# A change to a kernel

A Trainium2 kernel in raw Bass. Each change is traced through the code before it is run; then its result is given, and at the end why.

## The inputs

From the reference program:

~~~python
D_MODEL = 1024
BATCH = 1
SEQ = 512
DEPTH = 2
DEC_BATCH = 8
DEC_SEQ = 16
PAST_LEN = 256
CHUNK = 64
Q_BLOCK = 128
N_A = DEPTH // 2
N_B = DEPTH - N_A
SB_HEADS = 16
SB_HEAD_DIM = D_MODEL // SB_HEADS
SB_WIDTH = SB_HEADS * SB_HEAD_DIM
DA_HEADS = 8
DA_HEAD_DIM = D_MODEL // (2 * DA_HEADS)
DA_V_DIM = 2 * DA_HEAD_DIM
DA_WIDTH = DA_HEADS * DA_V_DIM
DA_QK_WIDTH = DA_HEADS * 2 * DA_HEAD_DIM
ROT_DIM = DA_HEAD_DIM // 4
ROPE_THETA = 500000.0
NORM_EPS = 1e-6
MASK_VALUE = -1e30
kernel_name = "yoco_stickbreak_diffattn_stream_step"
_drawn_inputs = setup_inputs
def setup_inputs(seed: int = 0) -> dict:
    key = jax.random.key(seed)
    ks = jax.random.split(key, 32)
    f32 = jnp.float32
    D = D_MODEL
    sd = D ** -0.5
    def nrm(k, shape, s=1.0):
        return jax.random.normal(k, shape, f32) * s
    def gain(k, shape):
        return 1.0 + 0.05 * jax.random.normal(k, shape, f32)
    return {
        "x_prompt": nrm(ks[0], (BATCH, SEQ, D)),
        "x_sample": nrm(ks[1], (DEC_BATCH, DEC_SEQ, D)),
        "c_prompt": nrm(ks[2], (BATCH, D)),
        "c_sample": nrm(ks[3], (DEC_BATCH, D)),
        "cache_a_k": nrm(ks[4], (N_A, DEC_BATCH, PAST_LEN, SB_HEADS, SB_HEAD_DIM)),
        "cache_a_v": nrm(ks[5], (N_A, DEC_BATCH, PAST_LEN, SB_HEADS, SB_HEAD_DIM)),
        "cache_b_k": nrm(ks[6], (DEC_BATCH, PAST_LEN, DA_HEADS, 2, DA_HEAD_DIM)),
        "cache_b_v": nrm(ks[7], (DEC_BATCH, PAST_LEN, DA_HEADS, DA_V_DIM)),
        "ln_pre_a": gain(ks[8], (N_A, D)),
        "ln_post_a": gain(ks[9], (N_A, D)),
        "mod_w_a": nrm(ks[10], (N_A, D, 3 * D), sd),
        "mod_b_a": nrm(ks[11], (N_A, 3 * D), 0.02),
        "w_in_a": nrm(ks[12], (N_A, D, 4 * SB_WIDTH), sd),
        "w_out_a": nrm(ks[13], (N_A, SB_WIDTH, D), SB_WIDTH ** -0.5),
        "ln_kv": gain(ks[14], (D,)),
        "mod_w_kv": nrm(ks[15], (D, 2 * D), sd),
        "mod_b_kv": nrm(ks[16], (2 * D,), 0.02),
        "w_kv_b": nrm(ks[17], (D, DA_QK_WIDTH + DA_WIDTH), sd),
        "ln_pre_b": gain(ks[18], (N_B, D)),
        "ln_post_b": gain(ks[19], (N_B, D)),
        "mod_w_b": nrm(ks[20], (N_B, D, 3 * D), sd),
        "mod_b_b": nrm(ks[21], (N_B, 3 * D), 0.02),
        "w_in_b": nrm(ks[22], (N_B, D, DA_QK_WIDTH + DA_WIDTH), sd),
        "w_out_b": nrm(ks[23], (N_B, DA_WIDTH, D), DA_WIDTH ** -0.5),
        "lambda_q1": nrm(ks[24], (N_B, DA_HEAD_DIM), 0.1),
        "lambda_k1": nrm(ks[25], (N_B, DA_HEAD_DIM), 0.1),
        "lambda_q2": nrm(ks[26], (N_B, DA_HEAD_DIM), 0.1),
        "lambda_k2": nrm(ks[27], (N_B, DA_HEAD_DIM), 0.1),
        "subln_b": gain(ks[28], (N_B, DA_V_DIM)),
    }
def setup_inputs(seed=0):
    import zlib
    import numpy as np
    out = dict(_drawn_inputs(seed))
    spreads = {}
    factors = {'mod_b_kv': 2.701, 'lambda_q1': 5.746, 'lambda_k1': 8.0}
    for name, (base, spread) in spreads.items():
        noise = np.random.default_rng([zlib.crc32(name.encode()), seed]).standard_normal(out[name].shape)
        drawn = base * np.exp(spread * noise) if base else spread * noise
        out[name] = __import__('jax').numpy.asarray(drawn.astype(out[name].dtype))
    for name, factor in factors.items():
        out[name] = (out[name] * factor).astype(out[name].dtype)
    return out
~~~

## The kernel

This version passes the check below. Parts that the changes do not touch are left out, as marked.

~~~python
import math
from contextlib import ExitStack
import numpy as np
import concourse.bass as bass
from concourse import mybir
from concourse.alu_op_type import AluOpType as ALU
F32 = mybir.dt.float32
BF16 = mybir.dt.bfloat16
F32R = mybir.dt.float32r
ACT = mybir.ActivationFunctionType
AX = mybir.AxisListType
P = 128
D = 1024
KT = D // P
SEQ = 512
NT = SEQ // P
NSEQ = 8
NEW = 16
TT = NT + 1
TOK = TT * P
PAST = 256
PK = PAST // P
KEYS = PAST + NEW
PAIRS = 8
HD = 64
NC = 512
ROWS = 1 + NSEQ
# ... lines 28 to 65 left out
def build(nc, i, o):
    ctx = ExitStack()
    with ctx:
# ... lines 69 to 78 left out
        X, RA, RB, RC, RD, KN = (region(20) for _ in range(6))
        WR, RH = region(16), region(5)
        def tok(r):
            return r.rearrange("p (t n) -> p t n", t=TT)
        def feat(r):
            return r.rearrange("p (k n) -> p k n", k=KT)
# ... lines 85 to 89 left out
        hhl = sb("h_parts", [P, 2, KT, TOK], F32R)
        whl = sb("w_parts", [P, 2, 2, 2 * NC], F32R)
        hhi, hlo = hhl[:, 0], hhl[:, 1]
        x = tok(X)
        wraw = [sub(WR, 4 * b, 2 * NC) for b in range(2)]
        mraw = [cut(WR, 8 + 4 * b, k=2, n=NC) for b in range(2)]
        G = [sb(f"gate_{l}", [P, 2, D]) for l in "ab"]
        modT = sb("modT", [P, 6, KT, ROWS])
        const = sb("const", [P, C_N])
        ident = const[:, C_ID:C_ID + P]
        maskf = cut(WR, 12, n=3 * P + NEW)
        maskb = sb("maskb", [P, 2 * P + NEW + P], BF16)
        mask_sb, mask_da = maskb[:, 0:P], maskb[:, P:2 * P]
        mask_new, identb = maskb[:, 2 * P:2 * P + NEW], maskb[:, 2 * P + NEW:]
        lnT = sb("lnT", [P, 3, KT])
        biasT = sb("biasT", [P, 6, KT])
# ... lines 106 to 114 left out
        first = [cut(r, 0, k=KT, n=NC) for r in (RA, RB, RC, RD)]
        cT, cin = cut(RH, 0, k=KT, r=32), cut(RH, 1, k=KT, r=ROWS)
        lamv = cut(RH, 1.5, a=4, d=HD)
        gvec = [[sub(X, 8 * l + 4 * b, D) for b in range(2)] for l in range(2)]
        def msum(m):
            return sub(RH, 3, NC) if m % 2 == 0 else sub(RC, 16, NC) if m < 4 else sub(X, 16, NC)
# ... lines 121 to 125 left out
        junk = [sub(RH, 2 * b, NC) for b in range(2)]
        qz = cut(WR, 8, b=2, h=2, n=NC)
        AT = cut(KN, 0, h=2, j=NT, q=NC)
        vst = cut(KN, 16, b=2, j=NT, n=P)
        beta, stay, ex = cut(X, 0, b=4, n=NC), cut(X, 8, b=4, n=NC), cut(X, 16, b=2, n=NC)
        pr, wT = cut(KN, 0, b=2, c=2, n=NC), cut(KN, 8, b=2, n=NC)
# ... lines 132 to 149 left out
        ps = [ctx.enter_context(nc.psum_tensor(f"bank{b}", [P, NC], F32)) for b in range(8)]
# ... lines 151 to 173 left out
        def piece(w, c, s):
            return w.rearrange("(k p) n -> p k n", p=P)[:, 2 * s:2 * s + 2, NC * c:NC * (c + 1)]
# ... lines 176 to 182 left out
        A0, YA, B0, YB = 0, 6, 8, 14
        dst_of = {"ak": knat, "av": v, "aq": qnat, "bk": kbn, "bv": vb, "bq": qbn}
        freed, count = {}, {"act": 0, "dve": 0}
        for ci, (kind, _, _) in enumerate(chunks):
            for t in range(TT):
                engines = ("act", "dve") if kind[0] == "y" else (("act", "dve")[t % 2],)
                freed[ci, t] = []
                for e in engines:
                    count[e] += 1
# ... lines 192 to 198 stand in the diff
            task_end.append(len(tasks))
# ... lines 200 to 206 stand in the diff
        s_maskb, s_silu_c, s_cz, s_lam, s_lamx, s_sub = (sem(n) for n in (
            "masks_cast", "silu_c", "c_zeroed", "lambda_dots", "lambda_exp", "subln_scaled"))
        s_gb, s_first = sem("gate_vectors_in"), [sem(f"first_in{n}") for n in range(4)]
        s_w, s_mw = [sem(f"weights_in{b}") for b in range(2)], [sem(f"mod_weights_in{b}") for b in range(2)]
        s_whi, s_wlo, s_wu = sem("w_high"), sem("w_low"), sem("w_slot_used")
        s_mu, s_macc, s_msum, s_mout, s_mdone = (sem(n) for n in (
            "mod_slot_used", "mod_first_summed", "mod_partial_read", "mod_out", "mod_read"))
        s_dve = sem("dve_chain")
# ... lines 215 to 219 left out
        s_hhi, s_hlo, s_hhs, s_hls = sem("h_high"), sem("h_low"), sem("h_high_samples"), sem("h_low_samples")
# ... lines 221 to 227 left out
        s_ghi, s_glo, s_g, s_gr = ([sem(f"g_{n}_{l}") for l in "ab"] for n in ("w_high", "w_low", "projected", "read"))
# ... lines 229 to 253 left out
        def wait_chunk_read(eng, ci):
            for t in (TT - 2, TT - 1):
                wait_read(eng, ci, t)
# ... lines 257 to 263 stand in the diff
        for st, groups, banks in STAGES:
            tr_of[st] = []
            for g, grp in enumerate(groups):
                affine = st in ("xa", "xb")
                engines = ["dve"] if (affine and grp[0] == "s") or st == "og" else ["act", "dve"] if st == "xb" \
                    else [("act", "dve")[g % 2]]
                tr_of[st].append((len(uses), grp))
                uses.append((engines, banks[g % len(banks)]))
        def tr_done(n, e):
            return sum(e in u for u, _ in uses[:n + 1])
        def wait_tr_read(eng, n):
            for e in uses[n][0]:
                eng.wait_ge({"act": s_trA, "dve": s_trV}[e], tr_done(n, e))
        def wait_group_read(eng, st, grp):
            wait_tr_read(eng, next(n for n, g in tr_of[st] if g == grp))
        def wait_stage_read(eng, st):
            n = tr_of[st][-1][0]
# ... lines 281 to 284 left out
            kind, k = grp
            return dst[:, k, 0:SEQ] if kind == "p" else dst[:, 4 * k:4 * k + 4, SEQ:TOK]
        def tr_bank(n, grp):
# ... lines 288 to 295 stand in the diff
        for idx in range(len(ALL)):
            beside.setdefault((A0 + 2, idx + 1) if idx < 7 else (A0 + 3, idx - 6), []).append(("ka", idx))
            beside.setdefault((YB - 2, idx // 2), []).append(("kb", idx))
        for idx in range(len(HALVES[0])):
            beside.setdefault((YA - 1, idx + 1), []).append(("q1a", idx))
            beside.setdefault((YB - 1, idx + 3), []).append(("q1b", idx))
        H_BASE = {"xa": 0, "ya": KT, "kv": 2 * KT, "b": 3 * KT, "yb": 4 * KT}
        h_src = {"xa": h32a, "ya": feat(RB), "kv": hkv32, "b": hb32, "yb": gT}
        def split_ready(eng, name, k):
            if name in ("xa", "kv"):
                st = "xa" if name == "xa" else "xb"
                wait_group_read(eng, st, ("p", k))
                wait_group_read(eng, st, ("s", k // 4))
            elif name == "ya":
                eng.wait_ge(s_gate, k + 1)
            elif name == "b":
                wait_slot_used(eng, SL * 11 + k // 2)
            else:
# ... lines 314 to 321 stand in the diff
        block = ctx.enter_context(nc.Block())
        @block.sync
        def _(sp):
            sp.dma_start(cin, i["cT"]).then_inc(s_c, 16)
            sp.dma_start(const[:, :], i["consts"]).then_inc(s_const, 16)
            sp.dma_start(first[0], i["mod_w_a"][0].rearrange("(k p) n -> p k n", p=P)[:, :, 0:NC]).then_inc(s_first[0], 16)
            sp.dma_start(x[:, 0:NT, :], i["x_prompt"].rearrange("b (t p) n -> p (b t) n", p=P)).then_inc(s_x, 16)
            sp.dma_start(x[:, NT, :], i["x_sample"].rearrange("s q n -> (s q) n")).then_inc(s_x, 16)
            sp.dma_start(maskf, i["masks"]).then_inc(s_mask, 16)
            sp.dma_start(lnT[:, :, :], i["lnT"]).then_inc(s_vec, 16)
# ... lines 332 to 348 stand in the diff
                sp.dma_start(gvec[l][0], bias[0, 2 * D:3 * D].partition_broadcast(P)).then_inc(s_gb, 16)
                sp.dma_start(gvec[l][1], ln[0].partition_broadcast(P)).then_inc(s_gb, 16)
            sp.wait_ge(s_maskb, 1)
            for n in range(SL * YA):
# ... lines 353 to 355 left out
                for b in range(2):
                    m = order[4 + 2 * ci + b]
                    sp.dma_start(mraw[b], piece(mods[m][1], mods[m][2], s)).then_inc(s_mw[b], 16)
                if 2 <= n + 2 < SL * YA:
                    load(n + 2)
            def gates(l, slots):
                def one(p, b):
                    sp.dma_start(wraw[b].rearrange("p (k n) -> p k n", k=KT), gcols[l][:, :, bass.ts(p, P)]).then_inc(s_gw[l][b], 16)
# ... lines 364 to 370 left out
            gates(0, SL * YA)
# ... lines 372 to 382 left out
            load(SL * YA)
            load(SL * YA + 1)
# ... lines 385 to 397 left out
            for n in range(SL * YA + 2, SL * B0 + 2):
# ... lines 399 to 415 left out
            def load_caches(first, b, out, key=True):
                s = first + b
# ... lines 418 to 424 left out
                if out:
                    rows_out(first + (b - 2), b)
# ... lines 427 to 442 left out
            sp.wait_ge(s_tr, tr_of["og"][-1][0] + 1)
# ... lines 444 to 453 left out
        def _(pool):
# ... lines 455 to 465 left out
            def stage_q(p, b, src, done, scores, per):
                pool.wait_ge(scores, p * per + (HEAD - per))
                for h in range(2):
                    rows = slice(HD * h, HD * (h + 1))
# ... lines 470 to 481 left out
            pool.wait_ge(s_mu, SL * YA)
# ... lines 483 to 485 left out
            wait_stage_read(pool, "q1a")
# ... lines 487 to 499 left out
            def residual(layer):
                pool.wait_ge(s_xr, 32 + 16 * layer)
                for t in range(TT):
                    pool.wait_ge(s_ys, layer * TT + t + 1)
                    nc.gpsimd.tensor_tensor(x[:, t, 0:NC], x[:, t, 0:NC], ysb[:, t, 0:NC], ALU.add).then_inc(s_x2p, 1)
# ... lines 505 to 526 left out
        def _(act):
# ... lines 528 to 531 left out
            nc.scalar.activation(cT[:, :, 0:ROWS], cin, ACT.Silu).then_inc(s_silu_c, 1)
            act.wait_ge(s_lam, 1)
            nc.scalar.activation(small[:, 2:4], small[:, 0:2], ACT.Exp).then_inc(s_lamx, 1)
            def square_sums(stage, dst, ready):
                for t in range(TT):
                    ready(t)
                    nc.scalar.activation(dst[:, t, :], x[:, t, :], ACT.Square,
                                         accum_out=ss[:, TT * stage + t:TT * stage + t + 1]).then_inc(s_ss, 1)
                act.wait_ge(s_var, stage + 1)
                nc.scalar.activation(ss[:, TT * stage:TT * (stage + 1)], ss[:, TT * stage:TT * (stage + 1)],
                                     ACT.Sqrt).then_inc(s_sqrt, 1)
                act.wait_ge(s_rstd, stage + 1)
                for t in NORM_ACT:
                    nc.scalar.activation(dst[:, t, :], x[:, t, :], ACT.Copy, scale=rstd[:, TT * stage + t:TT * stage + t + 1])\
                        .then_inc(s_xhA, 1)
            def w_high(n):
                if n >= SL * len(chunks):
                    return
                act.wait_ge(s_w[n % 2], 16 * (n // 2 + 1))
                if n >= 2:
                    wait_slot_used(act, n - 2)
                nc.scalar.activation(whl[:, n % 2, 0, :], wraw[n % 2], ACT.Copy).then_inc(s_whi, 1)
            def h_high(name, k):
                split_ready(act, name, k)
                n = h_columns(name)
                nc.scalar.activation(hhi[:, k, n], h_src[name][:, k, n], ACT.Copy).then_inc(s_hhi, 1)
# ... lines 558 to 560 left out
            def y_scale(layer, t):
                act.wait_ge(s_yr, layer * TT + t + 1)
                act.wait_ge(s_pjV, freed[(YA, YB)[layer], t][1][1])
                nc.scalar.activation(ysb[:, t, 0:NC], ysb[:, t, 0:NC], ACT.Copy, scale=yvar[:, 0, t:t + 1]).then_inc(s_ys, 1)
            def read(ci):
                kind, c = chunks[ci][0], chunks[ci][2]
                for t in range(TT):
                    for e, v_ in freed[ci, t]:
# ... lines 569 to 579 left out
                        else:
                            nc.scalar.activation(dst_of[kind][:, t, NC * (c % 2):NC * (c % 2 + 1)], ps[t][:, :],
                                                 ACT.Copy).then_inc(s_pjA, 1)
            def read_group(stage, idx, dst):
                n, grp = tr_of[stage][idx]
# ... lines 585 to 587 left out
            def stream(c0, c1, split=1, ahead=0):
                for n in range(SL * c0, SL * c1):
                    if SL * c0 + split <= n + 1 < SL * c1 + ahead:
                        w_high(n + 1)
                    for stage, idx in beside_slot(n):
                        read_group(stage, idx, tr_out[stage])
                    if n % SL == SL - 1:
                        read(n // SL)
                    if n // SL == 11:
                        for k in range(2 * (n % SL), 2 * (n % SL) + 2):
                            h_high("b", k)
            def affine(dst, k, bank, vs):
                nc.scalar.activation(dst, bank, ACT.Identity, bias=modT[:, vs, k, 0:1], scale=modT[:, vs + 1, k, 0:1])\
                    .then_inc(s_trA, 1)
            act.wait_ge(s_x, 32)
# ... lines 603 to 619 stand in the diff
            def g_high(l, p, b):
                act.wait_ge(s_gw[l][b], (p - b) * 8 + 16)
                act.wait_ge(s_g[l], p * 2 + (HEAD - 2))
# ... lines 623 to 626 left out
            wait_stage_read(act, "q2a")
            wait_chunk_read(act, 5)
            act.wait_ge(s_mdone, len(tasks))
# ... lines 630 to 695 left out
            w_high(SL * YA)
            act.wait_ge(s_gr[0], HEAD + 2 * PAIRS)
            for k in range(KT):
                nc.scalar.activation(gT[:, k, :], gT[:, k, :], ACT.Silu).then_inc(s_gact, 1)
                if k >= 1:
                    h_high("ya", k - 1)
            h_high("ya", KT - 1)
            stream(YA, B0, ahead=1)
# ... lines 704 to 707 left out
            w_high(SL * B0 + 1)
            modulate("xb", "kv", hkv32, 2)
            act.wait_ge(s_xs, 16 * TT)
            stream(B0, YB, 2)
# ... lines 712 to 729 left out
            def pair_b(p, b, more):
                for u in range(NT):
                    if u < NT - 1:
                        exps(p, u + 1)
                    elif more:
# ... lines 735 to 745 left out
            for idx in range(len(HALVES[1])):
# ... lines 747 to 764 left out
            def sample_b(s, b, more, tile=None, silus=()):
# ... lines 766 to 775 left out
                if tile is not None:
# ... lines 777 to 791 left out
            head_root(slice(0, NT * PAIRS), 1)
            act.wait_ge(s_gr[1], HEAD + 2 * PAIRS)
            w_high(SL * YB)
            sample_b(NSEQ - 1, 1, False, silus=(0, 1))
            silu(2)
            w_high(SL * YB + 1)
            silu(3)
            h_high("yb", 0)
            silu(4)
            h_high("yb", 1)
            for k in (5, 6, 7):
                silu(k)
            h_high("yb", 2)
            act.wait_ge(s_oin, 16)
            squares(NT)
            h_high("yb", 3)
            h_high("yb", 4)
            head_root(slice(NT * PAIRS, TT * PAIRS), 2)
            for k in (5, 6, 7):
                h_high("yb", k)
            for j in range(2):
                wait_group_read(act, "og", ("s", j))
                part = (slice(None), slice(4 * j, 4 * j + 4), slice(SEQ, TOK))
                nc.scalar.activation(hhi[part], gT[part], ACT.Copy).then_inc(s_hhs, 1)
            stream(YB, len(chunks), 2)
# ... lines 817 to 820 left out
        def _(dve):
# ... lines 822 to 829 left out
            nc.vector.memset(cT[:, :, ROWS:32], 0.0).then_inc(s_cz, 1)
            def norm(stage, dst):
                a, b = TT * stage, TT * (stage + 1)
                dve.wait_ge(s_ss, b)
                nc.vector.tensor_scalar(ss[:, a:b], ss[:, a:b], 1.0 / D, EPS, ALU.mult, ALU.add).then_inc(s_var, 1)
                dve.wait_ge(s_sqrt, stage + 1)
                nc.vector.reciprocal(rstd[:, a:b], ss[:, a:b]).then_inc(s_rstd, 1)
                dve.wait_ge(s_rstd, stage + 1)
# ... lines 838 to 840 left out
            def read_partial(m):
                if m >= 2:
                    dve.wait_ge(s_mout, task_end[m - 2 if m < 6 else 2 * m - 7])
                if m < 4:
# ... lines 845 to 851 stand in the diff
                dve.wait_ge(s_mout, n + 1)
                if c < 4:
                    vi = {"a": 0, "kv": 2, "b": 4}[group] + c // 2
                    k = slice(4 * (c % 2), 4 * (c % 2) + 4)
                    dst = modT[:, vi, k, :]
                    bias = biasT[:, vi, k].unsqueeze(2).to_broadcast([P, 4, ROWS])
                    src = mod_bank(n)[:, 0:4 * ROWS].rearrange("p (k r) -> p k r", k=4)
                    if vi % 2 == 0:
                        nc.vector.tensor_tensor(dst, src, bias, ALU.add).then_inc(s_mdone, 1)
                    else:
                        link(nc.vector.tensor_tensor(dst, src, bias, ALU.add))
                        ln = lnT[:, vi // 2, k].unsqueeze(2).to_broadcast([P, 4, ROWS])
                        link(nc.vector.tensor_scalar(dst, dst, 1.0, None, ALU.add))
                        nc.vector.tensor_tensor(dst, dst, ln, ALU.mult).then_inc(s_mdone, 1)
                else:
                    layer = 0 if group == "a" else 1
                    half = slice(NC * (c - 4), NC * (c - 3))
                    dve.wait_ge(s_gb, 64)
                    dst = G[layer][:, r, half]
                    link(nc.vector.tensor_tensor(dst, ps[7][:, :], gvec[layer][0][:, half], ALU.add))
                    nc.vector.tensor_tensor(dst, dst, gvec[layer][1][:, half], ALU.mult).then_inc(s_mdone, 1)
            def w_low(n):
                if n >= SL * len(chunks):
                    return
                dve.wait_ge(s_whi, n + 1)
                nc.vector.tensor_tensor(whl[:, n % 2, 1, :], wraw[n % 2], whl[:, n % 2, 0, :].bitcast(F32), ALU.subtract)\
                    .then_inc(s_wlo, 1)
            def h_low(name, k):
                dve.wait_ge(s_hhi, H_BASE[name] + k + 1)
                n = h_columns(name)
                nc.vector.tensor_tensor(hlo[:, k, n], h_src[name][:, k, n], hhi[:, k, n].bitcast(F32), ALU.subtract)\
                    .then_inc(s_hlo, 1)
# ... lines 884 to 886 left out
            def residual(layer, t):
# ... lines 888 to 891 left out
                dve.wait_ge(s_pjV, freed[(YA, YB)[layer] + 1, t][1][1])
                nc.vector.scalar_tensor_tensor(x[:, t, NC:D], ysb[:, t, NC:D], yvar[:, 0, t:t + 1], x[:, t, NC:D],
                                               ALU.mult, ALU.add).then_inc(s_x2, 1)
            def read(ci):
                kind, c = chunks[ci][0], chunks[ci][2]
                for t in range(TT):
                    for e, v_ in freed[ci, t]:
# ... lines 899 to 901 left out
                        if kind[0] == "y":
                            dst = ysb[:, t, NC * c:NC * (c + 1)]
                            dve.wait_ge(s_pjA, freed[ci, t][0][1])
                        else:
                            dst = dst_of[kind][:, t, NC * (c % 2):NC * (c % 2 + 1)]
                        if kind[0] == "y" and c == 1:
                            y_variance(int(ci >= YB), t)
                        if kind[0] == "y":
                            gate = G[int(ci >= YB)][:, int(t == NT), NC * c:NC * (c + 1)]
# ... lines 911 to 915 left out
            def read_group(stage, idx, dst):
                n, grp = tr_of[stage][idx]
# ... lines 918 to 920 left out
            def stream(c0, c1, split=1, ahead=0):
                for n in range(SL * c0, SL * c1):
                    ci, s = divmod(n, SL)
                    if SL * c0 + split <= n + 1 < SL * c1 + ahead:
                        w_low(n + 1)
                    if n == SL * (YB - 1):
                        wait_chunk_read(dve, YB - 2)
                        rotate(qbn, gate0, 0, PAIRS)
                    for stage, idx in beside_slot(n):
                        read_group(stage, idx, tr_out[stage])
                    todo = tasks_of(ci - 1) if ci < YA else []
                    if s < len(todo):
                        finish_task(todo[s])
                    if s == SL - 1:
                        if ci < YA:
                            read_partial(4 + ci)
                        read(ci)
                    if ci == 11:
                        h_low("b", 2 * s)
                        h_low("b", 2 * s + 1)
                    if n == SL * 10 - 1:
                        wait_chunk_read(dve, 9)
                        rotate(kbn, gate0, 0, 2 * PAIRS)
# ... lines 944 to 951 left out
                                                const[:, C_M0:C_M0 + 1], ALU.mult, ALU.add))
            link(nc.vector.tensor_scalar(subs[:, :], subs[:, :], 1.0 - LAMBDA_INIT, None, ALU.mult))
            read_partial(0)
# ... lines 955 to 968 stand in the diff
                src = ps[uses[n][1]][:, :].rearrange("p (k s q) -> p k s q", k=4, q=NEW)
                sc, sh = (modT[:, vs + a, k, 1:ROWS].unsqueeze(3).to_broadcast([P, 4, NSEQ, NEW]) for a in (1, 0))
                link(nc.vector.tensor_tensor(d, src, sc, ALU.mult))
                return nc.vector.tensor_tensor(d, d, sh, ALU.add)
            def prompt_affine(dst, n, k, vs):
# ... lines 974 to 987 stand in the diff
                x1, x2 = h4[:, :, :, 0:HALF], h4[:, :, :, HALF:ROT]
                cs, sn = (const[:, c_:c_ + TT * HALF].rearrange("p (t d) -> p t d", t=TT).unsqueeze(2)
# ... lines 990 to 993 left out
                nc.vector.tensor_tensor(tm[1], x2, sn, ALU.mult)
                link(nc.vector.tensor_tensor(tm[2], x1, sn, ALU.mult))
# ... lines 996 to 1002 stand in the diff
                read_group("q2a", idx, qT)
            dve.wait_ge(s_stored["ak"], 32)
# ... lines 1005 to 1060 left out
            def take_o(s):
                dve.wait_ge(c_ot, s + (HEAD + 1))
                for h in range(2):
                    rows = slice(HD * h, HD * (h + 1))
# ... lines 1065 to 1067 left out
            def sample_a(s, b, first=False):
                read_k(ktc, c_kt, c_krV, s + 1, 1 - b)
                if not first:
# ... lines 1071 to 1082 left out
            w_low(SL * YA)
            dve.wait_ge(c_od, HEAD + NSEQ)
            for k in range(KT):
                dve.wait_ge(s_gact, k + 1)
                nc.vector.tensor_tensor(qT[:, k, :], qT[:, k, :], gT[:, k, :], ALU.mult).then_inc(s_gate, 1)
                if k >= 1:
                    h_low("ya", k - 1)
            h_low("ya", KT - 1)
            stream(YA, B0, ahead=1)
            residual(0, NT)
            norm(1, xh2)
            for idx, (n, (kind, k)) in enumerate(tr_of["xb"]):
                if idx == 4:
                    w_low(SL * B0 + 1)
                dve.wait_ge(s_tr, n + 1)
                if kind == "p":
                    dve.wait_ge(s_trA, tr_done(n, "act"))
                    prompt_affine(hb32, n, k, 4).then_inc(s_trV, 1)
# ... lines 1101 to 1109 stand in the diff
            rotate(qbn, gate0, PAIRS, 2 * PAIRS)
            dve.wait_ge(s_stored["bk"], 32)
            def maxes(p, u):
# ... lines 1113 to 1133 left out
            def pair_b(p, b, more):
                for u in range(NT):
# ... lines 1136 to 1138 left out
                    elif more:
# ... lines 1140 to 1143 left out
            for idx in range(len(HALVES[1])):
# ... lines 1145 to 1183 left out
            def head_variance(c0, c1):
                dve.wait_ge(s_oss, HEAD + c1)
                c = slice(PAIRS * c0, PAIRS * c1)
                nc.vector.tensor_scalar(osum[:, c], osum[:, c], 1.0 / P, EPS, ALU.mult, ALU.add).then_inc(s_ov, 1)
            def head_norm(n, c0, c1):
                c = slice(PAIRS * c0, PAIRS * c1)
# ... lines 1190 to 1195 left out
            def gate_groups(groups):
                for n, grp in groups:
                    dve.wait_ge(s_tr, n + 1)
                    dve.wait_ge(s_gact, KT + (KT if grp[0] == "s" else grp[1] + 1))
# ... lines 1200 to 1203 left out
            w_low(SL * YB)
            og = tr_of["og"]
            gate_groups(og[0:2])
            h_low("yb", 0)
            gate_groups(og[2:3])
            h_low("yb", 1)
            w_low(SL * YB + 1)
            gate_groups(og[3:4])
            h_low("yb", 2)
# ... lines 1213 to 1215 left out
            h_low("yb", 3)
            gate_groups(og[6:8])
            h_low("yb", 4)
            head_norm(2, NT, TT)
            gate_groups(og[8:10])
            for j in range(2):
                dve.wait_ge(s_hhs, j + 1)
                part = (slice(None), slice(4 * j, 4 * j + 4), slice(SEQ, TOK))
                nc.vector.tensor_tensor(hlo[part], gT[part], hhi[part].bitcast(F32), ALU.subtract).then_inc(s_hls, 1)
            for k in (5, 6, 7):
                h_low("yb", k)
            stream(YB, len(chunks), 2)
            residual(1, NT)
        @block.tensor
        def _(pe):
            for s in (a_z, a_t, a_av, c_kt, c_z, c_t, c_av, c_ot, b_s, b_t, b_o, d_kt, d_s, d_wt, d_o, *s_g):
                pe.sem_inc(s, HEAD)
            mm, tp = nc.tensor.matmul, nc.tensor.transpose
            def parts(out, a, w, start, stop):
                (ah, al), (wh, wl) = a, w
                mm(out, ah, wh, start=start, stop=False)
                mm(out, ah, wl, start=False, stop=False)
                return mm(out, al, wh, start=False, stop=stop)
            def second(n):
                pos, r = tasks[n]
                pe.wait_ge(s_msum, sum_of(pos) + 1)
                if n:
                    pe.wait_ge(s_mdone, n)
                m, c, bank = msum(sum_of(pos)), mods[order[pos]][2], mod_bank(n)
                rows = slice(0, P) if pos < 4 else slice(HD * (pos % 2), HD * (pos % 2) + HD)
                if c < 4:
                    for f in range(4):
                        last = mm(bank[:, ROWS * f:ROWS * (f + 1)], m[rows, P * f:P * (f + 1)],
                                  const[rows, C_SEL:C_SEL + ROWS], start=True, stop=True)
                else:
                    c0 = (C_EXP, C_EXS)[r]
                    last = mm(bank[:, :], const[rows, c0:c0 + P], m[rows], start=True, stop=True)
# ... lines 1253 to 1263 stand in the diff
                n = SL * ci + s
                if s == 0 and ci:
                    pe.wait_ge(s_msum, 4 + ci)
                for b in range(2):
                    pe.wait_ge(s_mw[b], 16 * (n + 1))
                    for kk in range(2):
                        j = 2 * b + kk
                        last = mm(ps[5][32 * j:32 * j + 32, :], cT[:, 2 * s + kk, :], mraw[b][:, kk, :],
                                  start=s == 0, stop=s == SL - 1, skip_group_check=True)
                last.then_inc(s_mu, 1)
            def turn(stage, idx):
                src = tr_src[stage]
                n, (kind, k) = tr_of[stage][idx]
                same = [m for m in range(n) if uses[m][1] == uses[n][1]]
                if same:
                    wait_tr_read(pe, same[-1])
                if stage == "og":
                    pe.wait_ge(s_og, NT if kind == "p" else TT)
                for b in range(4):
                    t, f = (b, k) if kind == "p" else (NT, 4 * k + b)
                    if stage in ("xa", "xb"):
                        ready, mine = (s_xh, NORM_DVE) if t in NORM_DVE else (s_xhA, NORM_ACT)
                        pe.wait_ge(ready, len(mine) * int(stage == "xb") + mine.index(t) + 1)
                    last = tp(ps[uses[n][1]][:, P * b:P * (b + 1)], src[:, t, P * f:P * (f + 1)], ident)
                last.then_inc(s_tr, 1)
            tr_src = {"xa": xh, "ka": knat, "q1a": qnat, "q2a": qnat, "xb": xh2, "kb": kbn, "q1b": qbn, "q2b": qbn, "og": obuf}
            natural_ready = {"ka": lambda: wait_chunk_read(pe, A0 + 1), "q1a": lambda: wait_chunk_read(pe, YA - 2),
                             "kb": lambda: pe.wait_ge(s_rot, 1), "q1b": lambda: pe.wait_ge(s_rot, 2)}
            def project(ci, name):
                steps = [(k, t) for k in range(KT) for t in range(TT)]
                if ci >= YA:
                    steps[-2 * TT:] = [(k, t) for t in range(TT) for k in (KT - 2, KT - 1)]
                if ci == YB:
                    late = [(k, NT) for k in range(KT // 2)]
                    early = [(k, t) for k in range(KT // 2) for t in range(NT)]
                    steps = early + late + steps[TT * KT // 2:]
                for k, t in steps:
                    s, kk = divmod(k, 2)
                    n = SL * ci + s
                    if t == 0:
                        if kk == 0:
                            pe.wait_ge(s_wlo, n + 1)
                        for stage, idx in beside.get((ci, k), []):
                            if idx == 0:
# ... lines 1308 to 1313 stand in the diff
                        wait_read(pe, ci - 1, t)
                    w = [whl[:, n % 2, a, :].rearrange("p (k n) -> p k n", k=2)[:, kk, :] for a in range(2)]
                    tt = slice(P * t, P * (t + 1))
                    last = parts(ps[t][:, :], (hhi[:, k, tt], hlo[:, k, tt]), w, k == 0, k == KT - 1)
                    if k == KT - 1:
                        last.then_inc(s_pj, 1)
                    if kk == 0 or t < NT:
                        continue
                    if s < SL - 1:
                        last.then_inc(s_wu, 1)
                    if ci < YA:
                        side_mods(ci, s)
                    todo = tasks_of(ci - 1) if ci < YA else []
                    if s < len(todo):
                        if todo[s] == 4:
                            wait_stage_read(pe, "xa")
# ... lines 1330 to 1343 stand in the diff
                second(n)
            def gate(l, p, b, n):
                half, kq = divmod(n, 4)
# ... lines 1347 to 1350 left out
                w = [whl[:, b, a, :].rearrange("p (k n) -> p k n", k=KT) for a in range(2)]
                for k in (2 * kq, 2 * kq + 1):
                    tt = slice(320 * half, 320 * (half + 1))
                    last = parts(ps[7][:, 0:320], (w[0][:, k, :], w[1][:, k, :]), (hhi[:, k, tt], hlo[:, k, tt]),
                                 k == 0, k == KT - 1)
                if kq == 3:
                    last.then_inc(s_g[l], 1)
            pe.wait_ge(s_mdone, len(tasks))
            pe.wait_ge(s_maskb, 1)
            wait_chunk_read(pe, YA - 1)
            wait_stage_read(pe, "q1a")
            pe.wait_ge(s_zero, 4)
            def scores_a(p, b, u):
# ... lines 1364 to 1368 left out
                mm(ps[u % 4][:, 0:w], qz[:, b, h, P * q:P * (q + 1)], kT[:, p, 0:w], start=True, stop=True)
                mm(ps[u % 4][:, P * q:w], identb, mask_sb, start=False, stop=True, skip_group_check=True).then_inc(a_z, 1)
            def turn_a(p, u):
# ... lines 1372 to 1374 left out
                for j in range(q + 1):
                    last = tp(ps[4 + u % 2][:, P * j:P * (j + 1)], beta[:, u % 4, P * j:P * (j + 1)], ident)
                last.then_inc(a_t, 1)
            def values_a(p, b):
# ... lines 1379 to 1381 left out
                for j in range(NT):
                    for h in range(2):
                        last = mm(ps[6][HD * h:HD * (h + 1), P * j:SEQ], vst[:, b, j, HD * h:HD * (h + 1)],
                                  AT[:, h, j, P * j:SEQ], start=j == 0, stop=True, skip_group_check=True)
                last.then_inc(a_av, 1)
# ... lines 1387 to 1399 left out
            for idx in range(len(HALVES[1])):
                turn("q2a", idx)
            wait_stage_read(pe, "q2a")
# ... lines 1403 to 1407 left out
            def turn_k(kcs, k_in, ready, done, s, b):
                pe.wait_ge(k_in[b], (s - b) * 8 + 16)
                for c in range(4):
                    pe.wait_ge(done[c % 2], s * 2 + (HEAD + c // 2))
                    for a in range(2):
                        for k in range(PK):
                            last = tp(ps[c % 2][:, PAST * a + P * k:PAST * a + P * (k + 1)],
                                      kcs[b][:, k, P * (2 * c + a):P * (2 * c + a + 1)], ident)
                    last.then_inc(ready, 1)
            def scores_s(s, ktcs, b, q, k_read, staged, ready, free, add_mask):
# ... lines 1418 to 1420 left out
                for g in range(2):
                    pe.wait_ge(free, s * 2 + (HEAD + g - 1))
                    for j in range(4):
                        last = mm(ps[2 + g][32 * j:32 * j + 32, 0:KEYS], q[:, 4 * g + j, :], ktcs[b][:, 4 * g + j, :],
                                  start=True, stop=True, skip_group_check=True)
                    if add_mask:
                        last = mm(ps[2 + g][:, PAST:KEYS], identb, mask_new, start=False, stop=True, skip_group_check=True)
                    last.then_inc(ready, 1)
            def turn_o(s, b):
                pe.wait_ge(c_or, s + (HEAD + 1))
                pe.wait_ge(c_od, s + HEAD)
                for g in range(2):
                    last = tp(ps[7][:, P * g:P * (g + 1)], so[:, b, P * g:P * (g + 1)], ident)
                last.then_inc(c_ot, 1)
            def sample_a(s, b, more, first=False):
                if more:
                    turn_k(kc, c_k, c_kt, (c_krA, c_krV), s + 1, 1 - b)
                if not first:
                    turn_o(s - 1, 1 - b)
                for g in range(2):
                    pe.wait_ge(c_mul, s * 2 + (HEAD + g + 1))
                    pe.wait_ge(c_at, s * 2 + (HEAD + g - 1))
                    for k in range(3):
                        w = P if k < 2 else NEW
                        last = tp(ps[4 + g][0:w, P * k:P * (k + 1)], sbeta[:, g, P * k:P * k + w], ident)
                    last.then_inc(c_t, 1)
# ... lines 1447 to 1451 left out
                for g in range(2):
                    pe.wait_ge(c_at, s * 2 + (HEAD + g + 1))
                    for k in range(3):
                        w = P if k < 2 else NEW
                        for j in range(4):
                            pair = slice(P * (4 * g + j), P * (4 * g + j + 1))
                            v_ = vc[b][:, k, pair] if k < 2 else vnew[b][0:NEW, pair]
                            last = mm(ps[6][32 * j:32 * j + 32, P * g:P * (g + 1)], sAT[0:w, g, k, 32 * j:32 * j + 32], v_,
                                      start=k == 0, stop=k == 2, skip_group_check=True)
                last.then_inc(c_av, 1)
# ... lines 1462 to 1465 left out
            sample_a(0, 0, True, first=True)
# ... lines 1467 to 1476 left out
            for ci in range(YA, B0):
# ... lines 1478 to 1485 left out
            def scores_b(p, b, u):
# ... lines 1487 to 1491 left out
                for c in range(2):
                    mm(ps[2 * (u % 2) + c][:, 0:w], qz[:, b, c, P * q:P * (q + 1)], kbT[:, p, 0:w], start=True, stop=True)
                    last = mm(ps[2 * (u % 2) + c][:, P * q:w], identb, mask_da, start=False, stop=True, skip_group_check=True)
                last.then_inc(b_s, 1)
            def turn_b(p, u):
                pe.wait_ge(b_w, p * NT + (HEAD + u + 1))
                pe.wait_ge(b_wt, p * NT + (HEAD + u - 1))
                for j in range(NT - u):
                    last = tp(ps[4 + u % 2][:, P * j:P * (j + 1)], pr[:, u % 2, 0, P * j:P * (j + 1)], ident)
                last.then_inc(b_t, 1)
            def values_b(p, u):
                pe.wait_ge(b_wt, p * NT + (HEAD + u + 1))
                pe.wait_ge(b_or, p * NT + (HEAD + u))
                for j in range(NT - u):
                    last = mm(ps[6][:, 0:P], wT[:, u % 2, P * j:P * (j + 1)], vb[:, j, bass.ts(p, P)],
                              start=j == 0, stop=j == NT - 1 - u)
                last.then_inc(b_o, 1)
# ... lines 1509 to 1531 left out
            def sample_b(s, b, more):
# ... lines 1533 to 1536 left out
                for k in range(3):
                    w = P if k < 2 else NEW
                    for g in range(2):
                        last = mm(ps[4][0:w, P * k:P * (k + 1)], spr[:, g, P * k:P * k + w], cmat[:, g, :],
                                  start=g == 0, stop=g == 1)
                last.then_inc(d_wt, 1)
# ... lines 1543 to 1548 left out
                for g in range(2):
                    for k in range(3):
                        w = P if k < 2 else NEW
                        for j in range(4):
                            hh = 4 * g + j
                            v_ = vcb[b][:, k, g, P * j:P * (j + 1)] if k < 2 else vnewb[b][0:NEW, g, P * j:P * (j + 1)]
                            last = mm(ps[5][32 * j:32 * j + 32, P * g:P * (g + 1)], swT[0:w, k, NEW * hh:NEW * hh + 32], v_,
                                      start=k == 0, stop=k == 2, skip_group_check=True)
                last.then_inc(d_o, 1)
# ... lines 1558 to 1599 left out
~~~

## The check

Each version is built for the chip and then run in the instruction-level simulator with its race detector on. The run must end, and the outputs must be finite and agree with the reference within bounds. A version can fail by a data race, a semaphore race, a deadlock, NaN or inf, wrong values, a read of memory that it has not written, or a refusal by the build. The simulator fills memory that was never written with NaN and refuses most reads of bytes that still belong to an earlier tile. The race detector takes semaphore waits and drains, with what follows from them, as order. Queue order serves between TensorE's matmuls and transposes, except in the row-tile case below; on another engine it does not order a compute instruction's write after an earlier compute instruction's read, whatever the distance. It also counts as data races, when nothing orders them, two engines on one PSUM bank and 32-partition quadrant, reads included; two matmuls from different row tiles of one tiling mode into one bank and quadrant; and two Pool instructions in which different Q7 cores both read or both write the same 16 partitions, the cores being counted from each operand's start partition. A wait on an engine's compute instruction covers its earlier compute instructions. Most reads of SBUF or PSUM bytes last written under another tensor's name are refused, padding included.

## Change 1, to the kernel above

~~~diff
--- before.py
+++ after.py
@@ -192,7 +192,7 @@
                     freed[ci, t].append((e, count[e]))
         mods = [("a", i["mod_w_a"][0], c) for c in range(6)] + [("kv", i["mod_w_kv"], c) for c in range(4)] \
             + [("b", i["mod_w_b"][0], c) for c in range(6)]
-        order = [0, 1, 2, 3, 4, 5, 14, 15, 6, 7, 8, 9, 10, 11, 12, 13]
+        order = [0, 2, 1, 3, 4, 5, 14, 15, 6, 7, 8, 9, 10, 11, 12, 13]
         tasks, task_end = [], []
         for pos, m in enumerate(order):
             tasks += [(pos, r) for r in range(1 if mods[m][2] < 4 else 2)]
@@ -200,7 +200,9 @@
         def sum_of(pos):
             return pos if pos < 4 else 4 + (pos - 4) // 2
         def mod_bank(n):
-            return ps[7] if n >= 4 else ps[2 + n % 2]
+            return ps[7] if n >= 2 else ps[2 + n]
+        def sum_bank(m):
+            return ps[m] if m < 2 else ps[7] if m < 4 else ps[5]
         def tasks_of(ci):
             return [n for n, (pos, _) in enumerate(tasks) if 0 <= ci < 6 and pos in (4 + 2 * ci, 5 + 2 * ci)]
         s_const, s_mask, s_x, s_c, s_vec = sem("const_in"), sem("mask_in"), sem("x_in"), sem("c_in"), sem("vectors_in")
@@ -257,7 +259,7 @@
         ALL = [("s", 0), ("s", 1)] + [("p", k) for k in range(KT)]
         MIXED = [("s", 0)] + [("p", k) for k in range(4)] + [("s", 1)] + [("p", k) for k in range(4, KT)]
         HALVES = [[("s", j)] + [("p", 4 * j + k) for k in range(4)] for j in range(2)]
-        STAGES = [("xa", MIXED, (6, 7)), ("ka", ALL, (6,)), ("q1a", HALVES[0], (6,)), ("q2a", HALVES[1], (4, 5, 6)),
+        STAGES = [("xa", MIXED, (6, 7, 6, 7, 6, 6, 7, 6, 7, 6)), ("ka", ALL, (6,)), ("q1a", HALVES[0], (6,)), ("q2a", HALVES[1], (4, 5, 6)),
                   ("xb", MIXED, (5, 6, 7)), ("kb", ALL, (5, 6, 7)), ("q1b", HALVES[0], (5, 6, 7)), ("q2b", HALVES[1], (4, 5, 6, 7)),
                   ("og", ALL[2:] + ALL[:2], (5, 6, 7))]
         tr_of, uses = {}, []
@@ -288,8 +290,9 @@
             b = ps[uses[n][1]]
             return b[:, :] if grp[0] == "p" else b[:, :].rearrange("p (a n) -> p a n", a=4)
         beside = {}
+        for k, idx in ((0, 4), (1, 5), (4, 7), (4, 8), (5, 9)):
+            beside.setdefault((A0, k), []).append(("xa", idx))
         for k, idx in ((0, 5), (0, 6), (1, 7), (1, 8), (2, 9)):
-            beside.setdefault((A0, k), []).append(("xa", idx))
             beside.setdefault((B0, k), []).append(("xb", idx))
         for k, idx in ((0, 4), (0, 5), (1, 6), (1, 7), (3, 8), (3, 9)):
             beside.setdefault((YB, k), []).append(("og", idx))
@@ -314,8 +317,10 @@
                 wait_group_read(eng, "og", ("p", k))
         def h_columns(name):
             return slice(0, SEQ if name == "yb" else TOK)
-        def split_behind(idx):
-            return {2: 0, 3: 1, 4: 2, 5: 3, 7: 4, 8: 5, 9: 6}.get(idx)
+        def split_behind(stage, idx):
+            if stage == "xa":
+                return {2: (0,), 3: (1,), 4: (2, 3), 6: (4,), 7: (5,), 8: (6,), 9: (7,)}.get(idx, ())
+            return {2: (0,), 3: (1,), 4: (2,), 5: (3,), 7: (4,), 8: (5,), 9: (6, 7)}.get(idx, ())
         tr_out = {"ka": kT, "q1a": qT, "kb": kbT, "q1b": qbT}
         def beside_slot(n):
             return [g for k in (2 * (n % SL), 2 * (n % SL) + 1) for g in beside.get((n // SL, k), []) if g[0] in tr_out]
@@ -332,17 +337,20 @@
             sp.dma_start(biasT[:, :, :], i["biasT"]).then_inc(s_vec, 16)
             sp.dma_start(lamv, i["lam"].partition_broadcast(P)).then_inc(s_vec, 16)
             sp.dma_start(subs[:, :], i["subln_b"].rearrange("a (n b) -> (a n) b", b=1)).then_inc(s_vec, 16)
-            for n in range(1, 4):
-                sp.dma_start(first[n], i["mod_w_a"][0].rearrange("(k p) n -> p k n", p=P)[:, :, NC * n:NC * (n + 1)])\
-                    .then_inc(s_first[n], 16)
+            def load_first(n):
+                cols = slice(NC * order[n], NC * (order[n] + 1))
+                sp.dma_start(first[n], i["mod_w_a"][0].rearrange("(k p) n -> p k n", p=P)[:, :, cols]).then_inc(s_first[n], 16)
             def load(n):
                 ci, s = divmod(n, SL)
                 if n >= 2:
                     sp.wait_ge(s_wlo, n - 1)
                 sp.dma_start(wraw[n % 2].rearrange("p (k n) -> p k n", k=2), piece(chunks[ci][1], chunks[ci][2], s))\
                     .then_inc(s_w[n % 2], 16)
+            load_first(1)
             load(0)
             load(1)
+            load_first(2)
+            load_first(3)
             sp.wait_ge(s_xhA, len(NORM_ACT))
             sp.wait_ge(s_xh, len(NORM_DVE))
             for l, (bias, ln) in enumerate(((i["mod_b_a"], i["ln_post_a"]), (i["mod_b_b"], i["ln_post_b"]))):
@@ -603,17 +611,19 @@
             square_sums(0, xh, lambda t: None)
             w_high(0)
             w_high(1)
-            act.wait_ge(s_mdone, 4)
             def modulate(stage, name, dst, vs):
                 for idx, (n, (kind, k)) in enumerate(tr_of[stage]):
+                    if stage == "xa" and idx in (0, 5):
+                        act.wait_ge(s_mdone, 2 if idx == 0 else 4)
                     if "act" in uses[n][0]:
                         act.wait_ge(s_tr, n + 1)
                         affine(dst[:, k, 0:SEQ], k, tr_bank(n, (kind, k)), vs)
-                    if split_behind(idx) is not None:
-                        h_high(name, split_behind(idx))
-                h_high(name, KT - 1)
+                    for k_ in split_behind(stage, idx):
+                        h_high(name, k_)
+                    if stage == "xa" and idx == 4:
+                        w_high(2)
             modulate("xa", "xa", h32a, 0)
-            stream(A0, YA, 2)
+            stream(A0, YA, 3)
             for idx in range(len(HALVES[1])):
                 read_group("q2a", idx, qT)
             act.wait_ge(s_stored["ak"], 32)
@@ -845,7 +855,7 @@
                     dve.wait_ge(s_macc, m + 1)
                 else:
                     dve.wait_ge(s_mu, SL * (m - 3))
-                nc.vector.tensor_copy(msum(m), ps[m % 2 if m < 4 else 5][:, :]).then_inc(s_msum, 1)
+                nc.vector.tensor_copy(msum(m), sum_bank(m)[:, :]).then_inc(s_msum, 1)
             def finish_task(n):
                 pos, r = tasks[n]
                 group, _, c = mods[order[pos]]
@@ -955,14 +965,11 @@
             finish_task(0)
             dve.wait_ge(s_x, 32)
             norm(0, xh)
-            for n in range(1, 4):
-                if n == 3:
-                    w_low(0)
-                read_partial(n)
-                finish_task(n)
-                if n == 1:
-                    dve.wait_ge(s_mask, 16)
-                    nc.vector.tensor_copy(maskb[:, :], maskf).then_inc(s_maskb, 1)
+            dve.wait_ge(s_mask, 16)
+            nc.vector.tensor_copy(maskb[:, :], maskf).then_inc(s_maskb, 1)
+            read_partial(1)
+            finish_task(1)
+            w_low(0)
             def sample_affine(dst, n, j, vs):
                 k = slice(4 * j, 4 * j + 4)
                 d = dst[:, k, SEQ:TOK].rearrange("p k (s q) -> p k s q", s=NSEQ)
@@ -974,14 +981,21 @@
                 return nc.vector.tensor_scalar(dst[:, k, 0:SEQ], ps[uses[n][1]][:, :], modT[:, vs + 1, k, 0:1],
                                                modT[:, vs, k, 0:1], ALU.mult, ALU.add)
             for idx, (n, (kind, k)) in enumerate(tr_of["xa"]):
+                if idx in (0, 5):
+                    dve.wait_ge(s_mdone, 2 if idx == 0 else 4)
                 if "dve" in uses[n][0]:
                     dve.wait_ge(s_tr, n + 1)
                     (prompt_affine if kind == "p" else sample_affine)(h32a, n, k, 0).then_inc(s_trV, 1)
-                if split_behind(idx) is not None:
-                    h_low("xa", split_behind(idx))
+                for k_ in split_behind("xa", idx):
+                    h_low("xa", k_)
                 if idx == 3:
                     w_low(1)
-            h_low("xa", KT - 1)
+                if idx == 4:
+                    read_partial(2)
+                    w_low(2)
+                    finish_task(2)
+                    read_partial(3)
+                    finish_task(3)
             def rotate(a, tmp, c0, c1):
                 c = c1 - c0
                 h4 = a[:, :, HD * c0:HD * c1].rearrange("p t (k d) -> p t k d", d=HD)
@@ -996,7 +1010,7 @@
                 link(nc.vector.tensor_tensor(x1, tm[0], tm[1], ALU.subtract))
                 link(nc.vector.tensor_tensor(tm[0], x2, cs, ALU.mult))
                 nc.vector.tensor_tensor(x2, tm[2], tm[0], ALU.add).then_inc(s_rot, 1)
-            stream(A0, YA, 2)
+            stream(A0, YA, 3)
             for n in tasks_of(YA - 1):
                 finish_task(n)
             for idx in range(len(HALVES[1])):
@@ -1101,9 +1115,8 @@
                 else:
                     sample_affine(hkv32, n, k, 2)
                     sample_affine(hb32, n, k, 4).then_inc(s_trV, 1)
-                if split_behind(idx) is not None:
-                    h_low("kv", split_behind(idx))
-            h_low("kv", KT - 1)
+                for k_ in split_behind("xb", idx):
+                    h_low("kv", k_)
             dve.wait_ge(s_xs, 16 * TT)
             stream(B0, YB, 2)
             wait_chunk_read(dve, YB - 1)
@@ -1253,11 +1266,11 @@
                 last.then_inc(s_mout, 1)
             def first_mod(n):
                 pe.wait_ge(s_first[n], 16)
-                if n >= 2:
-                    pe.wait_ge(s_msum, n - 1)
+                if n == 3:
+                    pe.wait_ge(s_mdone, 3)
                 for kk in range(2):
                     for j in range(4):
-                        last = mm(ps[n % 2][32 * j:32 * j + 32, :], cT[:, 4 * kk + j, :], first[n][:, 4 * kk + j, :],
+                        last = mm(sum_bank(n)[32 * j:32 * j + 32, :], cT[:, 4 * kk + j, :], first[n][:, 4 * kk + j, :],
                                   start=kk == 0, stop=kk == 1)
                 last.then_inc(s_macc, 1)
             def side_mods(ci, s):
@@ -1308,6 +1321,19 @@
                                 natural_ready[stage]()
                             turn(stage, idx)
                         pe.wait_ge(s_hlo, H_BASE[name] + k + 1)
+                    if ci == A0:
+                        if (k, t) == (1, 0):
+                            wait_tr_read(pe, tr_of["xa"][3][0])
+                            first_mod(2)
+                        elif (k, t) == (2, 0):
+                            second(2)
+                        elif (k, t) == (2, 3):
+                            first_mod(3)
+                        elif (k, t) == (3, 1):
+                            second(3)
+                        elif (k, t) == (3, 4):
+                            pe.wait_ge(s_mdone, 4)
+                            turn("xa", 6)
                     if t == NT and name == "yb":
                         pe.wait_ge(s_hls, k // 4 + 1)
                     if k == 0 and ci:
@@ -1330,14 +1356,14 @@
                         second(todo[s])
             pe.wait_ge(s_silu_c, 1)
             pe.wait_ge(s_const, 16)
-            for n in range(4):
-                if n == 3:
-                    turn("xa", 0)
-                    turn("xa", 1)
-                first_mod(n)
-                second(n)
-            for idx in range(2, 5):
-                turn("xa", idx)
+            first_mod(0)
+            second(0)
+            first_mod(1)
+            turn("xa", 0)
+            turn("xa", 1)
+            second(1)
+            turn("xa", 2)
+            turn("xa", 3)
             for ci in range(A0, YA):
                 project(ci, "xa")
             for n in tasks_of(YA - 1):
~~~

### Trace

1. The hunks, in order.
- `order` swaps positions 1 and 2.
- `mod_bank` sends tasks 2 and up to `ps[7]`. New `sum_bank` uses banks 0, 1, 7, 7, then 5.
- The "xa" banks become (6,7,6,7,6,6,7,6,7,6).
- `beside` holds xa 4, 5, 7, 8, 9 at k = 0, 1, 4, 4, 5. `split_behind` gains a stage and returns tuples.
- SP: `load_first` follows `order`, and weights 0 and 1 load before first 2 and 3.
- ACT: waits on `s_mdone` 2 then 4, `w_high(2)` after idx 4, stream split 3.
- DVE: the partial copy uses `sum_bank`. Masks are cast before partial 1. Tasks 2 and 3 and `w_low(2)` move after idx 4. Stream split 3.
- The "kv" low split uses the new tuples.
- PE: the waits of `first_mod` change, insertions enter `project` at A0, and the prologue is shortened.

2. Does the order give the right scales in time? Position 1 is now c = 2, so `vi` = 0 + 2//2 = 1 and k = 0..3. Task 0 (c = 0) is vi 0, k 0..3. After `s_mdone` 2, shift and scale exist for features 0..3. Positions 2 and 3 (c = 1, 3) supply k 4..7. xa idx 0..4 are s0, p0, p1, p2, p3, all below 4; idx 5..9 are s1, p4..p7. Thresholds 2 and 4 match. `load_first` takes columns `NC * order[n]`, and `second` and `finish_task` use `mods[order[pos]]`, so data and label agree. The first DMA loads chunk 0 = `order[0]`.

3. Prologue on PE. `first_mod(0)` writes `ps[0]`, `second(0)` writes `ps[2]`, `first_mod(1)` writes `ps[1]`. Turns 0 and 1 write banks 6 and 7. `second(1)` waits `s_msum` 2 and `s_mdone` 1, then writes `ps[3]`. DVE runs partial 0, task 0, norm, mask cast, partial 1, task 1, `w_low(0)`. Norm needs only ACT's squares and root. Turns 0 and 1 need `s_xh` and `s_xhA`, which precede partial 1. No cycle. `lnT` is first read one task earlier; the `s_vec` wait is in left-out lines, but `subs`, the last of those loads, is scaled before `read_partial(0)`.

4. Do projections overwrite banks 0..3 too soon? At k = 0 PE waits `s_hlo` 1. `h_low("xa", 0)` follows `finish_task(1)` on DVE, so the wait covers every DVE read of banks 0..3.

5. Banks 6 and 7 for xa. Engines: 0 dve, 1 dve, 2 act, 3 dve, 4 act, 5 dve, 6 act, 7 dve, 8 act, 9 dve. Bank 6 serves 0, 2, 4, 5, 7, 9; bank 7 serves 1, 3, 6, 8. `turn` waits on `same[-1]`, the previous user: turn 5 waits for ACT's read of 4, turn 7 for DVE's read of 5. PE turns run 4 (k=0), 5 (k=1), 6 (3,4), 7 and 8 (k=4), 9 (k=5), in index order, so `s_tr` ≥ n+1 stays meaningful.

6. Bank 7 between turns 3 and 6:
- `first_mod(2)` at (1,0) follows `wait_tr_read(... [3][0])`; idx 1 is an earlier DVE read.
- `second(2)` at (2,0) waits `s_msum` 3, so the partial has been copied out.
- `first_mod(3)` at (2,3) waits `s_mdone` 3, after task 2's read.
- `second(3)` at (3,1) waits `s_msum` 4.
- Turn 6 waits `s_mdone` 4.

Every handover between PE and DVE has a semaphore. `first_mod` uses column tiles with all 128 rows, and positions below 4 use full `rows`, so no row tiles meet. The dropped `s_msum` wait for n ≥ 2 belonged to banks 0 and 1, which `first_mod` no longer reuses. The open groups sit in banks 0..4, so a `start` in bank 7 clears no bits of theirs: the Trainium skill says it clears bits over its own 2 KiB bank only.

7. Can the middle section deadlock? ACT at idx 4 reads p3, does `h_high` 2 and 3, then `w_high(2)`: `s_w[0]` ≥ 32 and slot 0 used. The slot is released at k=1, t=4. PE arrives there needing `s_hlo` 2 (DVE idx 3), turn 5 (ACT's read of idx 4) and `first_mod(2)` (a load). None needs `w_high(2)`. `load(2)` waits `s_wlo` 1, after SP's `s_maskb` wait; the cast precedes `w_low(0)`. DVE at idx 4 does `h_low` 2 and 3, partial 2 (`s_macc` 3), `w_low(2)` (`s_whi` 3), task 2 (`s_mout` 3). PE at (2,0) needs `s_wlo` 2, `s_hlo` 3 and `s_msum` 3, all earlier in DVE order. At (2,3) it needs task 2, which needs only `second(2)` and `w_low(2)`. k = 3 needs `s_hlo` 4, issued before partial 2. It runs through.

8. The tail. ACT idx 6 needs `s_mdone` 4 and turn 6; `h_high(4)` needs s1 from DVE idx 5, which comes after task 3. At k = 4 PE needs `s_wlo` 3, done. Turn 8 waits for ACT's read of idx 6, issued before `h_high(4)`. `h_high(5)` waits for DVE idx 7, while DVE's `h_low(4)` waits only for `s_hhi` 5. Turn 9 waits for DVE idx 7. High and low splits run k = 0..7 in order on both engines, as `H_BASE + k + 1` requires.

9. Streams with split 3: at n = 2, `3 <= 3`, so `w_high(3)` and `w_low(3)`. Slices 0, 1, 2 were issued once each before. `w_high(3)` waits for slot 1, released at k=3, t=4. k = 6 needs `s_wlo` 4. Consistent.

10. The msum buffers. msum(2) reuses `sub(RH, 3, NC)` after `s_mout` 1; msum(3) reuses RC at 16 after `s_mout` 2; partial 4 waits `task_end[2]` = 3. Each previous reader has finished.

11. What else may live in RC and RD while first 2, first 3 and msum 3 are alive? Affine writes to `h32a` now begin at `s_mdone` 2, while PE reads `first[2]` and `first[3]` later. If `h32a` lay in RC or RD that would be a race. Its definition is left out. RA and RB are finished at `s_mdone` 2, so those homes are safe. `xh` coexisted with all four first buffers before the change, so it is outside them. The chunk 0 outputs come after `s_pj`, past both sums. This stays open on unseen lines; no printed line shows an overlap.

12. Later stages. "ka" on bank 6 follows idx 9 (DVE). Task 4 in bank 7 follows `wait_stage_read(pe, "xa")`; PE has by then also waited `s_hlo` 8, which follows ACT's `h_high(7)`, after its idx 8 read. xb's split map issues 6 and 7 at idx 9, the same sequence as the removed trailing call.

13. Weighing: banks, counts and waits all close. The riskiest new access is the reuse of bank 7 for sums and task outputs amid the transposes, closed by `pe.wait_ge(s_mdone, 4)` before `turn("xa", 6)` and the earlier waits. The remaining doubt is the home of `h32a`, which would give a data race. The forecast is a pass.

Verdict before the run: it passes the check (chance of passing: 77 in 100).

### Result

The version passed the check.

## Why change 1 passed

A near version failed with a data race:

~~~text
RaceCondition: Single-core race (core 0)
READ(modT) without proper synchronization with prior op WRITE(modT) which is DVE instruction #19, but this READ is only synchronized with DVE instructions through #18.
Prior Instruction I-2649 : DVE TensorTensor wait:S[dve_chain]>=7 out=[dt.float32@modT_set+72:[[432, 128], [1, 36]]] in=[dt.float32@modT_set+72:[[432, 128], [1, 36]], dt.float32@lnT_set:[[24, 128], [1, 4], [0, 9]]] op=AluOpType.mult  update:S[mod_read]++1
[cut]
~~~

From that version to this one:

~~~diff
--- before.py
+++ after.py
@@ -982,4 +982,6 @@
                                                modT[:, vs, k, 0:1], ALU.mult, ALU.add)
             for idx, (n, (kind, k)) in enumerate(tr_of["xa"]):
+                if idx in (0, 5):
+                    dve.wait_ge(s_mdone, 2 if idx == 0 else 4)
                 if "dve" in uses[n][0]:
                     dve.wait_ge(s_tr, n + 1)
~~~

The easiest break is a Vector read-after-write on `modT`. Under the new `order`, `finish_task(1)` writes `modT` features 0 to 3 of the first scale. Each partition holds 6 × 8 × 9 = 432 elements, so that slice starts at 72 and spans 36, exactly the write the message prints. Group 0 of "xa" goes to `sample_affine`, which reads that slice on the same engine.

Its `s_tr` wait proves nothing here: PE issues `turn("xa", 0)` before `second(1)`. Only `w_low(0)` stands between, and queue order is not completion. The line that holds is `dve.wait_ge(s_mdone, 2 if idx == 0 else 4)`: 2 covers tasks 0 and 1, and 4 covers tasks 2 and 3 before group 5.

The near version lacks just that wait. The race detector then knows DVE only through #18 while #19 is the write; the reader is cut, likely group 0's scale multiply. Group 5 after `finish_task(3)` looks exposed likewise (not run).

The old kernel had cover: `second(3)` waited `s_mdone` 3, so DVE's `s_mout` 4 wait implied task 2's scale. The rule is in the check and the message. The Trainium skill's VectorE page also says DRAIN does not make a same-engine read-after-write safe, though it measured one intervening op as removing staleness.

On a chip. No chip run of this version is shown, and a pass in the simulator leaves that open.

The trace in hindsight. The outcome was right, and steps 4 to 8 carry it: bank handovers and the middle section close on printed waits. One sentence is false, though the outcome does not turn on it: step 6 says that the open groups sit in banks 0..4, but `side_mods` opens a group in `ps[5]` at k=1, t=4 (`start=s == 0`), which is still open while `second(2)`, `first_mod(3)` and `second(3)` write bank 7. Bank 5 is not bank 7 either, so step 6's conclusion stands.

The gap is an omission. Step 1 lists the `s_mdone` waits only for ACT; step 2 says "After `s_mdone` 2" without asking how DVE sees its own write complete. The added DVE wait, which the near version shows to be essential, is never quoted, and step 13 names bank 7 as riskiest instead.

Step 3's `s_vec` wait and step 11's home of `h32a` rested on left-out lines; the clean run shows no race there in the simulator.

To carry over. When a reordering moves a Vector write next to a Vector read of the same bytes, find a semaphore wait that covers the write's completion, directly or through another engine; a wait on transposes issued earlier does not.
